# A change to a kernel

A Trainium2 kernel in raw Bass. Each change is traced through the code before it is run; then its result is given, and at the end why.

## The inputs

From the reference program:

~~~python
D_MODEL = 1024
BATCH = 1
SEQ = 128
DEPTH = 2
DEC_BATCH = 1
DEC_SEQ = 512
PAST_LEN = 256
GRID_W = 64
HEAD_DIM = 64
MIX_W = D_MODEL
H_A = 6
A_W = H_A * HEAD_DIM
H_B = 6
KV_B = 2
B_W = H_B * HEAD_DIM
H_C = 4
DIFF_HD = 32
C_W = H_C * 2 * DIFF_HD
CONV_W = 3
CHUNK = 64
Q_BLOCK = 128
ROPE_THETA = 10000.0
D_FF = 2816
N_EXP = 8
TOP_K = 2
D_FF_E = 1408
N_DENSE = (DEPTH + 1) // 2
N_MOE = DEPTH // 2
EPS = 1e-6
SPLIT_SIZES = (3 * A_W, A_W, 2 * H_A, 2 * H_A, B_W, KV_B * HEAD_DIM, KV_B * HEAD_DIM, C_W, C_W, C_W)
IN_COLS = 3 * A_W + A_W + 4 * H_A + B_W + 2 * KV_B * HEAD_DIM + 3 * C_W
kernel_name = 'hymba_deltanet_gqa_diff_dit_step'
~~~

The reference program's inputs, by name, type and shape:

~~~text
x_prompt: float32 [1, 128, 1024]
x_sample: float32 [1, 512, 1024]
state_delta: float32 [1, 2, 2, 6, 64, 64]
cache_gqa_k: float32 [1, 2, 256, 2, 64]
cache_gqa_v: float32 [1, 2, 256, 2, 64]
cache_diff_k: float32 [1, 2, 256, 4, 2, 32]
cache_diff_v: float32 [1, 2, 256, 4, 64]
c: float32 [1, 1024]
c_ctx: float32 [1024]
ada_w: float32 [2, 1024, 6144]
ada_b: float32 [2, 6144]
norm_mix: float32 [2, 1024]
norm_ffn: float32 [2, 1024]
w_in: float32 [2, 1024, 2968]
conv_w: float32 [2, 3, 1152]
dn_a_log: float32 [2, 2, 6]
dn_dt_bias: float32 [2, 2, 6]
dn_norm: float32 [2, 64]
gqa_q_norm: float32 [2, 64]
gqa_k_norm: float32 [2, 64]
diff_lambda: float32 [2, 4, 32]
diff_norm: float32 [2, 64]
w_out: float32 [2, 1024, 1024]
ffn_w_gu: float32 [1, 1024, 5632]
ffn_w_down: float32 [1, 2816, 1024]
moe_router: float32 [1, 1024, 8]
moe_w_gu: float32 [1, 8, 1024, 2816]
moe_w_down: float32 [1, 8, 1408, 1024]
final_norm: float32 [1024]
~~~

## The kernel

This version passes the check below. Parts that the changes do not touch are left out, as marked.

~~~python
import math
from contextlib import ExitStack, contextmanager
import numpy as np
import concourse.bass as bass
from concourse import mybir
F32 = mybir.dt.float32
I32 = mybir.dt.int32
U32 = mybir.dt.uint32
F32R = mybir.dt.float32r
ACT = mybir.ActivationFunctionType
ALU = mybir.AluOpType
AX = mybir.AxisListType
P = 128
D = 1024
KC = D // P
T = 640
NT = T // P
# ... lines 18 to 26 left out
PAST = 256
HB, KVB = 6, 2
HC, DHC = 4, 32
# ... lines 30 to 33 left out
RMAX = 2 * T // BLK + NE - 1
EPS = 1e-6
STREAMS = ((0, P), (P, T))
HALVES = ((0, T // 2), (T // 2, T))
PIECES = ((0, P, 0, 0), (P, T // 2, 0, 1), (T // 2, T, 1, 1))
# ... lines 39 to 45 left out
    def __call__(self, ins, wait=True):
# ... lines 47 to 51 left out
def stage(nc, names):
    at = nc.next_id()
    sems = {n: nc.alloc_semaphore(f"{n}_{at}") for n in names.split()}
    with nc.Block() as block:
        yield block, sems
    nc.clear_and_free_semaphores(list(sems.values()))
    nc.all_engine_barrier()
# ... lines 59 to 62 left out
class Split:
    def __init__(self, k, scope, name, width, raw_slots, slots, tiles, sources, used=lambda n: ("w_used", n + 1)):
        def sb(n, shape, dt):
            return scope.enter_context(k.nc.sbuf_tensor(f"{n}_{name}", shape, dt))
# ... lines 67 to 88 left out
    def split_hi(self, act, s, n):
# ... lines 90 to 94 left out
        act.copy(self.hi[:, n % self.slots, 0:w], self.raw[:, q, 0:w]).then_inc(s["w_hi"], 1)
# ... lines 96 to 100 left out
class Kernel:
    def __init__(self, nc, i, o, ctx):
        self.nc, self.i, self.o = nc, i, o
        def sb(name, shape, dt=F32):
            return ctx.enter_context(nc.sbuf_tensor(name, shape, dt))
        self.ps = ctx.enter_context(nc.psum_tensor("ps", [P, 8, 512], F32))
        self.xT = sb("xT", [P, KC, T])
# ... lines 108 to 114 left out
        self.ident = self.cst[:, C_ID, :]
# ... lines 116 to 118 left out
    def prologue(self):
        nc, i, ps = self.nc, self.i, self.ps
        NW = 24
        SL = 4
        with ExitStack() as scope:
            def sb(name, shape, dt=F32):
                return scope.enter_context(nc.sbuf_tensor(name, shape, dt))
# ... lines 126 to 131 left out
            with stage(nc, names) as (block, s):
# ... lines 133 to 154 left out
                def _(pe):
                    pe.wait_ge(s["consts_in"], 16)
                    pe.wait_ge(s["rows_in"], 7 * 16)
                    for half, n in ((0, 112), (1, 94)):
                        pe.transpose(ps[:, half, 0:n], rows[0:n, half, :], self.ident[0:n, 0:n]
                                     ).then_inc(s["row_turned"], 1)
                    pe.wait_ge(s["x_in"], 32)
                    for t in range(NT):
                        for g in range(2):
# ... lines 164 to 166 left out
                            for c in range(4):
                                mm = pe.transpose(ps[:, 2 + n % 4, c * P:(c + 1) * P],
                                                  xin[:, t, (4 * g + c) * P:(4 * g + c + 1) * P], self.ident)
                            mm.then_inc(s["x_turned"], 1)
                    pe.wait_ge(s["cond"], 1)
                    for n in range(NW + 1):
# ... lines 173 to 180 left out
                        if n:
                            pe.wait_ge(s["mod_row"], n)
                            for m in range(4):
                                o = (4 * (n - 1) + m) * 2
                                mm = pe.transpose(ps[:, 6, o:o + 2], modr[:, (n - 1) % 2, m * P:(m + 1) * P], self.ident[0:2, 0:2])
                            mm.then_inc(s["mod_col"], 1)
                @block.scalar
                def _(act):
# ... lines 189 to 192 left out
                    for n in range(NW):
# ... lines 194 to 196 left out
                        act.copy(modr[:, n % 2, :], ps[0:2, n % 2, :]).then_inc(s["mod_row"], 1)
# ... lines 198 to 223 left out
    def norm_programs(self, s, sq, rstd, mul, add, h=None, parts=None):
        ps, xT = self.ps, self.xT
# ... lines 226 to 228 left out
        def act_rest(act):
            act.wait_ge(s["ms"], 2)
            act.activation(rstd, rstd, ACT.Sqrt).then_inc(s["root"], 1)
            for k in range(KC):
# ... lines 233 to 236 left out
                if parts:
                    act.wait_ge(s["moved"], 2 * k + 2)
                    act.copy(parts[0][:, k], sq[:, k]).then_inc(s["n_hi"], 1)
# ... lines 240 to 264 left out
    def norm(self, mul, add, h):
        nc = self.nc
        with ExitStack() as scope:
            sq = scope.enter_context(nc.sbuf_tensor(f"sq_{nc.next_id()}", [P, KC, T], F32))
            rstd = scope.enter_context(nc.sbuf_tensor(f"rstd_{nc.next_id()}", [P, T], F32))
            with stage(nc, self.NORM) as (block, s):
# ... lines 271 to 282 left out
    def mixer(self, l):
        nc, i, ps = self.nc, self.i, self.ps
        with ExitStack() as scope:
            def sb(name, shape, dt=F32):
                return scope.enter_context(nc.sbuf_tensor(f"{name}_{l}", shape, dt))
# ... lines 288 to 290 left out
            with ExitStack() as s2:
# ... lines 292 to 294 left out
                with ExitStack() as s3:
                    hi, lo = (s3.enter_context(nc.sbuf_tensor(f"h_{n}_{l}", [P, KC, T], F32R)) for n in ("hi", "lo"))
# ... lines 297 to 306 left out
            self.mhi, self.mlo = sb("mixed_hi", [P, KC, T], F32R), sb("mixed_lo", [P, KC, T], F32R)
            self.out_proj(l)
    def in_proj(self, l, hhi, hlo):
        nc, i, ps, tm = self.nc, self.i, self.ps, self.tm
# ... lines 311 to 313 left out
        PADW = T + 4
        at = (1, 131)
        with ExitStack() as scope:
            def sb(name, shape, dt=F32):
                return scope.enter_context(nc.sbuf_tensor(f"{name}_{l}", shape, dt))
# ... lines 319 to 325 left out
            sq, rstd = room[:, 0:KC * T].rearrange("p (c t) -> p c t", c=KC), room[:, KC * T:(KC + 1) * T]
            with stage(nc, names) as (block, s):
# ... lines 328 to 341 left out
                def _(pe):
# ... lines 343 to 358 left out
                    for tile in range(9, 17):
                        n, half = divmod(tile - 9, 2)
                        pe.wait_ge(s["w_lo"], tile + 1)
                        for t in range(NT):
# ... lines 363 to 370 left out
                            if half:
                                c = NT * (n - 1) + t
                                if 0 <= c < 9:
# ... lines 374 to 376 left out
                                    for u in range(NT):
                                        x0 = 0 if u == 0 else 130 + (u - 1) * P
                                        mm = pe.transpose(ps[:, 5 + u // 4, (u % 4) * P:(u % 4 + 1) * P],
                                                          pad[:, c, x0:x0 + P], self.ident)
                                    mm.then_inc(s["turned"], 1)
                @block.scalar
                def _(act):
# ... lines 384 to 386 left out
                    for c in range(9):
                        ws.split_hi(act, s, c + 1)
                        act.wait_ge(s["w_used"], c + 1)
                        act.copy(pad[:, c + 1, at[0]:at[0] + P], ps[:, 2 * (c % 4), 0:P])
                        act.copy(pad[:, c + 1, at[1]:at[1] + T // 2 - P], ps[:, 2 * (c % 4), P:T // 2]).then_inc(s["fm_act"], 1)
                    for q in range(20):
# ... lines 393 to 396 left out
                        act.copy(tm[:, t, n * TMT:(n + 1) * TMT], ps[:, t, 0:TMT]).then_inc(s["tm_out"], 1)
# ... lines 398 to 404 left out
                def _(dve):
# ... lines 406 to 409 left out
                    for c in range(9):
                        ws.split_lo(dve, s, c + 1)
                        dve.wait_ge(s["w_used"], c + 1)
                        dve.tensor_copy(pad[:, c + 1, at[1] + T // 2 - P:at[1] + 4 * P], ps[:, 2 * (c % 4) + 1, 0:T // 2]
# ... lines 414 to 444 left out
    def delta_prep(self, l):
        nc, i, ps, tm, qkv, bg = self.nc, self.i, self.ps, self.tm, self.qkv, self.bg
        with ExitStack() as scope:
            def sb(name, shape, dt=F32):
                return scope.enter_context(nc.sbuf_tensor(f"{name}_{l}", shape, dt))
# ... lines 450 to 455 left out
            with stage(nc, "par_in chain expd lnd neg g_done rooted qk_done turned kq_out cum eg_out half") as (block, s):
# ... lines 457 to 519 left out
                def _(pe):
# ... lines 521 to 527 left out
                    for t in range(NT):
# ... lines 529 to 531 left out
                        for pr in range(3):
                            for j, h0 in enumerate((HA, 0)):
                                n = 2 * pr + j
                                mm = pe.transpose(ps[:, 2 * (t % 2) + n // 4, (n % 4) * P:(n % 4 + 1) * P],
                                                  qkv[:, t, h0 + 2 * pr:h0 + 2 * pr + 2, :], self.ident)
                        mm.then_inc(s["turned"], 1)
    def delta_scan(self, l):
        nc, i, ps, qkv, bg = self.nc, self.i, self.ps, self.qkv, self.bg
        kqT, eg = self.kqT, self.eg
        W = HA * P
        with ExitStack() as scope:
            def sb(name, shape, dt=F32):
                return scope.enter_context(nc.sbuf_tensor(f"{name}_{l}", shape, dt))
            XT = sb("XT", [P, NT, 2, HA, P])
            AT = sb("AT", [P, NT, 2, HA, P])
            with ExitStack() as inner:
# ... lines 548 to 556 left out
                with stage(nc, "gu dm dexp kq kq_out mt xt0 ms y y_out p xt xturn x_out chain") as (block, s):
# ... lines 558 to 565 left out
                    def _(pe):
# ... lines 567 to 589 left out
                        for t in range(NT):
                            for lev in range(NLEV):
# ... lines 592 to 610 left out
                                if lev < NLEV - 1:
                                    for d in range(2):
# ... lines 613 to 616 left out
                                        for h in range(HA):
                                            mm = pe.transpose(head(in_x[d], h), XT[:, t, d, h], self.ident)
                                        mm.then_inc(s["xturn"], 1)
                    @block.scalar
                    def _(act):
                        def kq_copy(t, par):
# ... lines 623 to 625 left out
                            for j, dst in enumerate((MT[:, t % 2, 1], AT[:, t, 1])):
                                act.copy(dst[:, par:HA:2], forming.rearrange("p (i j n) -> p j i n", i=3, j=2)[:, j]
# ... lines 628 to 637 left out
                        for t in range(NT):
                            for lev in range(NLEV):
                                n = t * L + lev - 1
                                if lev:
                                    for d in range(2):
                                        act.wait_ge(s["y"], 2 * n + d + 1)
                                        act.copy(flat(Y[:, d]), in_y[d]).then_inc(s["y_out"], 1)
                                if lev < NLEV - 1:
                                    for d in range(2):
                                        act.wait_ge(s["xturn"], 2 * (n + 1) + d + 1)
                                        act.copy(flat(X[:, d]), in_x[d]).then_inc(s["x_out"], 1)
# ... lines 649 to 665 left out
                    def _(dve):
# ... lines 667 to 672 left out
                        def form(t, d):
# ... lines 674 to 684 left out
                            dve.tensor_tensor(XT[:, t, d], bcast_mid(self.ident, HA), XT[:, t, d], ALU.subtract
# ... lines 686 to 706 left out
            S = sb("S", [P, 2, 2, 3, 2 * HD])
# ... lines 708 to 718 left out
            with stage(nc, names) as (block, s):
# ... lines 720 to 741 left out
                def _(pe):
# ... lines 743 to 757 left out
                    for n0 in range(0, len(steps), 2):
                        for n in (n0, n0 + 1):
                            read_state(n)
                        for n in (n0, n0 + 1):
# ... lines 762 to 767 left out
                        for n in (n0, n0 + 1):
# ... lines 769 to 780 left out
                def _(dve):
# ... lines 782 to 784 left out
                    for n0 in range(0, len(steps), 2):
                        for n in (n0, n0 + 1):
# ... lines 787 to 791 left out
                        for n in (n0, n0 + 1):
# ... lines 793 to 797 left out
                        for n in (n0, n0 + 1):
# ... lines 799 to 802 left out
                        for n in (n0, n0 + 1):
# ... lines 804 to 808 left out
                            else:
                                first = n0 < 6
# ... lines 811 to 826 left out
    def attention(self, l):
        nc, i, ps, tm, mixed, oC, gdiff = self.nc, self.i, self.ps, self.tm, self.mixed, self.oC, self.gdiff
        lam_init = 0.8 - 0.6 * math.exp(-0.3 * l)
        NK = KEYS // P
        NC2 = 2 * HC
        V1 = HD + 1
        RB, RC = HD, 3 * DHC
        with ExitStack() as scope:
            def sb(name, shape, dt=F32):
                return scope.enter_context(nc.sbuf_tensor(f"{name}_{l}", shape, dt))
            qB = sb("qB", [P, HB, T], F32R)
            kB = sb("kB", [P, KVB, KEYS], F32R)
            kBlo = sb("kB_lo", [P, KVB, KEYS], F32R)
            qC = sb("qC", [P, NC2, T], F32R)
            kC = sb("kC", [P, NC2, KEYS], F32R)
            vB = sb("vB", [P, NK, KVB, V1])
            vC = sb("vC", [P, NK, HC, V1])
            nlam = sb("nlam", [P, 1])
            with ExitStack() as inner:
# ... lines 846 to 865 left out
                def source(item, kind):
                    what, t = item
                    d = (HD, DHC)[kind]
                    if what == "cache":
                        q, k = None, (ckB, ckC)[kind][:, t]
                    elif kind == 0:
# ... lines 872 to 875 left out
                def key0(item):
                    what, t = item
# ... lines 878 to 880 left out
                with stage(nc, names) as (block, s):
                    @block.sync
                    def _(sp):
# ... lines 884 to 893 left out
                        for u in range(2):
                            sp.dma_start(vB[:, 1 + u, :, 0:HD], i["cache_gqa_v"][0, l, u * P:(u + 1) * P]).then_inc(s["cache_in"], 16)
                            sp.dma_start(vC[:, 1 + u, :, 0:HD], i["cache_diff_v"][0, l, u * P:(u + 1) * P]).then_inc(s["cache_in"], 16)
# ... lines 897 to 906 left out
                    def _(pool):
                        for a in (slB[:, :, HD:HD + 2], skC[:, :, RC:RC + 2]):
                            pool.memset(a.bitcast(F32), 1.0).then_inc(s["ones"], 1)
                        for v, c0, n in ((vB, VB0, KVB), (vC, VC0, HC)):
                            pool.memset(v[:, :, :, HD:V1], 1.0).then_inc(s["v_in"], 1)
                            for t in range(NT):
                                kt = 0 if t == 0 else t + 2
                                pool.tensor_copy(v[:, kt, :, 0:HD], tm[:, t, c0:c0 + n * HD].rearrange("p (h d) -> p h d", d=HD)
# ... lines 915 to 924 left out
                    def _(dve):
                        chain = Chain(dve, s["chain"])
                        def split_lo(n):
                            for kind, (sq_, sk_hi, sk_lo) in enumerate((
                                    (sqB[:, :, 1], skB[:, :, 0], slB[:, :, 0:HD]),
                                    (sqC[:, :, 1], skC[:, :, 0:DHC], skC[:, :, 2 * DHC:3 * DHC]))):
                                q, k = source(items[n], kind)
                                dve.wait_ge(s["hi"], 2 * n + kind + 1)
                                last = dve.tensor_tensor(sk_lo, k, sk_hi.bitcast(F32), ALU.subtract)
                                if q is not None:
                                    q_hi = (sqB[:, :, 0], sqC[:, :, 0])[kind]
                                    last = dve.tensor_tensor(sq_, q, q_hi.bitcast(F32), ALU.subtract)
# ... lines 937 to 953 left out
                        for t in range(NT):
# ... lines 955 to 957 left out
                            for kind, (x0, hd, tab) in enumerate(((QB0, HD, 0), (QC0, DHC, 128)) if t else ()):
# ... lines 959 to 970 left out
                                dve.wait_ge(s["gate"], 6 * (t - 1) + 3 * kind + 3)
                                dve.tensor_tensor(x, ta, tb, ALU.add).then_inc(s["roped"], 1)
                                dve.wait_ge(s["roped"], 2 * (t - 1) + kind + 1)
                            split_lo(t + 1)
                        split_lo(NT + 1)
                        dve.wait_ge(s["lexp"], 1)
                        chain(dve.tensor_tensor(nlam[:], ls[:, 1:2], ls[:, 0:1], ALU.subtract))
                        chain(dve.tensor_scalar(nlam[:], nlam[:], -lam_init, None, ALU.add))
                        chain(dve.tensor_scalar(gdiff[:], gdiff[:], 1.0 - lam_init, None, ALU.mult))
                    @block.scalar
                    def _(act):
                        def split_hi(n):
                            what, t = items[n]
                            if what == "new":
                                act.wait_ge(s["roped" if t else "normed"], 2 * t if t else 1)
                            for kind, (sq_, sk_) in enumerate((
                                    (sqB[:, :, 0].unsqueeze(2), skB[:]),
                                    (sqC[:, :, 0:3:2], skC[:, :, 0:2 * DHC].rearrange("p h (u d) -> p h u d", u=2)))):
                                q, k = source(items[n], kind)
                                if n:
                                    act.wait_ge(s["turned"], 2 * (n - 1) + kind + 1)
                                last = act.copy(sk_, k.unsqueeze(2).to_broadcast(sk_.shape))
                                if q is not None:
                                    last = act.copy(sq_, q.unsqueeze(2).to_broadcast(sq_.shape))
                                last.then_inc(s["hi"], 1)
                        def evac(n):
                            what, t = items[n]
                            k0 = key0(items[n])
                            bank = [ps[:, b, :].rearrange("p (n q) -> p n q", q=P) for b in range(7)]
                            act.wait_ge(s["turned"], 2 * n + 1)
                            if what == "new":
                                act.copy(qB[:, 0:4, t * P:(t + 1) * P], bank[0])
                                act.copy(qB[:, 4:6, t * P:(t + 1) * P], bank[1][:, 0:2])
                            act.copy(kB[:, :, k0:k0 + P], bank[1][:, 2:4])
                            act.copy(kBlo[0:HD + 2, :, k0:k0 + P], bank[2][0:HD + 2, 0:2]).then_inc(s["t_out"], 1)
                            act.wait_ge(s["turned"], 2 * n + 2)
                            for b in range(2):
                                if what == "new":
                                    act.copy(qC[0:RC, 4 * b:4 * b + 4, t * P:(t + 1) * P], bank[3 + b][0:RC])
                                last = act.copy(kC[0:RC + 2, 4 * b:4 * b + 4, k0:k0 + P], bank[5 + b][0:RC + 2])
                            last.then_inc(s["t_out"], 1)
                        act.wait_ge(s["ms"], 1)
                        act.activation(r[:], r[:], ACT.Sqrt).then_inc(s["root"], 1)
                        act.wait_ge(s["ms"], 2)
                        act.activation(ro[:], ro[:], ACT.Sqrt).then_inc(s["root"], 1)
                        act.wait_ge(s["cache_in"], 96)
                        split_hi(0)
                        act.wait_ge(s["lsum"], 1)
                        act.activation(ls[:], ls[:], ACT.Exp).then_inc(s["lexp"], 1)
                        act.activation(tm[:, :, Z0:Z0 + AW], tm[:, :, Z0:Z0 + AW], ACT.Silu).then_inc(s["silu"], 1)
                        for n in range(1, len(items)):
                            split_hi(n)
                            evac(n - 1)
                        evac(len(items) - 1)
                    @block.tensor
                    def _(pe):
                        pe.wait_ge(s["ones"], 2)
                        for n, (what, t) in enumerate(items):
                            new = what == "new"
                            pe.wait_ge(s["lo"], 2 * n + 1)
                            if n:
                                pe.wait_ge(s["t_out"], 2 * n - 1)
                            out = [ps[:, b, :].rearrange("p (n q) -> p n q", q=P) for b in range(7)]
                            for h in range(HB if new else 0):
                                pe.transpose(out[h // 4][:, h % 4], sqB[:, h].rearrange("p u d -> p (u d)").bitcast(F32), self.ident)
                            for g in range(KVB):
                                pe.transpose(out[1][:, 2 + g], skB[:, g].rearrange("p u d -> p (u d)").bitcast(F32), self.ident)
                            for g in range(KVB):
                                mm = pe.transpose(out[2][0:HD + 2, g], slB[:, g].bitcast(F32), self.ident)
                            mm.then_inc(s["turned"], 1)
                            pe.wait_ge(s["lo"], 2 * n + 2)
                            if n:
                                pe.wait_ge(s["t_out"], 2 * n)
                            for h in range(NC2 if new else 0):
                                pe.transpose(out[3 + h // 4][0:RC, h % 4], sqC[:, h].rearrange("p u d -> p (u d)").bitcast(F32), self.ident)
                            for h in range(NC2):
                                mm = pe.transpose(out[5 + h // 4][0:RC + 2, h % 4], skC[:, h].bitcast(F32), self.ident)
                            mm.then_inc(s["turned"], 1)
            units = [("B", h, 0) for h in range(HB)] + [("C", h, m) for h in range(HC) for m in range(2)]
            NU, NKL = len(units), (PAST + 4 * P) // P
            PW = NKL * 4 * P + P
            pT = tm[:].rearrange("p t n -> p (t n)")[:, 0:2 * PW].rearrange("p (u n) -> p u n", u=2)
            qBx = sb("qB_hi_max", [P, 2, T], F32R)
            mx = sb("max", [P, 2, NT])
# ... lines 1055 to 1066 stand in the diff
                    for u in range(HB):
                        if u >= 2:
                            pool.wait_ge(s["ring_in"], score_item(u - 2, NKL) + 1)
                        pool.tensor_copy(qBx[0:HD, u % 2, :], qB[0:HD, u, :]).then_inc(s["q_hi"], 1)
                    if l == 0:
                        pool.memset(zero[:], 0.0).then_inc(s["zeroed"], 1)
                if l == 0:
                    @block.sync
                    def _(sp):
                        sp.wait_ge(s["zeroed"], 1)
                        n = 0
                        for slots in (self.slots_h, self.slots_y):
                            for r in range(slots.shape[0] // BLK):
                                sp.dma_start(slots[r * BLK:(r + 1) * BLK].rearrange("(p a) d -> p (a d)", a=2), zero[:]
                                             ).then_inc(s["filled"], 16)
                                n += 1
                        sp.wait_ge(s["filled"], 16 * n)
                @block.tensor
                def _(pe):
                    def scores(u, t):
                        kind, h, m = units[u]
                        n = NT * u + t
                        if n >= 2:
                            pe.wait_ge(s["smax"], n - 1)
                        k0, k1 = (0, P) if t == 0 else (P, KEYS)
                        qs = slice(t * P, (t + 1) * P)
                        for a in range(k0, k1, 512):
                            b = min(a + 512, k1)
                            out = ps[:, 2 * (n % 2) + (a - k0) // 512, 0:b - a]
                            if kind == "B":
                                pe.matmul(out, qB[:, h, qs], kB[:, h // 3, a:b], start=True, stop=False)
                                mm = pe.matmul(out, qB[0:HD, h, qs], kBlo[0:HD, h // 3, a:b], start=False, stop=True)
                            else:
                                c = 2 * h + m
                                mm = pe.matmul(out, qC[0:RC, c, qs], kC[0:RC, c, a:b], start=True, stop=True)
                        mm.then_inc(s["scores"], 1)
                    def turn_max(u):
                        rows = (RB if units[u][0] == "B" else RC) + 2
                        pe.wait_ge(s["nmax"], 2 * u + 2)
                        for j, tiles in enumerate((range(1, NT), range(1))):
                            item = max_item(u) + j
                            if item >= 2:
                                pe.wait_ge(s["ring_out"], item - 1)
                            for n, t in enumerate(tiles):
                                mm = pe.transpose(ps[0:rows, 4 + item % 2, n * P:(n + 1) * P],
                                                  mrow[:, u % 2, t, 0:rows].bitcast(F32), self.ident)
                            mm.then_inc(s["ring_in"], 1)
                    def key_major(u, k):
                        kind, h, m = units[u]
                        item = score_item(u, k)
                        pe.wait_ge(s["ring_out"], item - 1 if k else max_item(u) + 2)
                        ks = slice(P * (k + 1), P * (k + 2)) if k < NKL else slice(0, P)
                        qs = slice(P, T) if k < NKL else slice(0, P)
                        out = ps[:, 4 + item % 2, 0:(4 * P if k < NKL else P)]
                        if kind == "B":
                            if k == 0:
                                pe.wait_ge(s["q_hi"], u + 1)
                            pe.matmul(out, kB[:, h // 3, ks], qB[:, h, qs], start=True, stop=False)
                            mm = pe.matmul(out, kBlo[0:RB + 2, h // 3, ks], qBx[0:RB + 2, u % 2, qs], start=False, stop=True)
                        else:
# ... lines 1127 to 1158 stand in the diff
                            turn_max(u + 1)
                @block.vector
                def _(dve):
                    chain = Chain(dve, s["chain"])
                    def maxima(u):
                        kind, h, m = units[u]
                        for t in range(NT):
                            n = NT * u + t
                            dve.wait_ge(s["scores"], n + 1)
                            sc = ps[:, 2 * (n % 2):2 * (n % 2) + 2, :].rearrange("p b n -> p (b n)")[:, 0:(NKL * P if t else P)]
                            dve.tensor_reduce(mx[:, u % 2, t:t + 1], sc, AX.X, ALU.max).then_inc(s["smax"], 1)
                        dve.wait_ge(s["smax"], NT * (u + 1))
                        if u >= 2:
                            dve.wait_ge(s["ring_in"], max_item(u - 2) + 2)
                        c = RB if kind == "B" else RC
                        dve.tensor_scalar(mrow[:, u % 2, :, c], mx[:, u % 2], -1.0, None, ALU.mult).then_inc(s["nmax"], 1)
                        dve.wait_ge(s["nmax"], 2 * u + 1)
                        dve.scalar_tensor_tensor(out=mrow[:, u % 2, :, c + 1], in0=mx[:, u % 2], scalar=-1.0,
                                                 in1=mrow[:, u % 2, :, c].bitcast(F32), op0=ALU.mult, op1=ALU.subtract
# ... lines 1178 to 1185 stand in the diff
                            chain(dve.tensor_scalar(inv, inv, nlam[:, 0:1], None, ALU.mult))
                        dst = mixed[:, :, AW + h * HD:AW + (h + 1) * HD] if kind == "B" else oc1[:] if m else oC[:, :, h]
                        dve.tensor_tensor(dst, po[:, :, 0:HD], bcast_last(inv, HD), ALU.mult).then_inc(s["o_out"], 1)
                        if m:
                            dve.wait_ge(s["o_out"], u + 1)
# ... lines 1191 to 1201 stand in the diff
                        kind, h, m = units[u]
                        r0 = RB if kind == "B" else RC
                        q = qBx[:, u % 2] if kind == "B" else qC[:, 2 * h + m]
                        for j, (a, b) in enumerate(((P, T), (0, P))):
# ... lines 1206 to 1211 stand in the diff
                        scale = HD ** -0.5 if kind == "B" else DHC ** -0.5
                        if u >= 2:
                            act.wait_ge(s["pv"], u - 1)
                        for k in range(NKL + 1):
                            item = score_item(u, k)
                            n = 4 * P if k < NKL else P
# ... lines 1218 to 1225 stand in the diff
            def sb(name, shape, dt=F32):
                return scope.enter_context(nc.sbuf_tensor(f"{name}_{l}", shape, dt))
            dsq = sb("d_sq", [P, NT, HC, HD])
            dr = sb("d_r", [P, NT, HC])
            w = self.i["w_out"][l].rearrange("(c p) n -> p c n", p=P)
            ws = Split(self, scope, f"out_{l}", KC * P, 3, 2, range(KC), lambda m: [(w[:, :, m * P:(m + 1) * P], KC)])
            with stage(nc, "chain ms root o_done turned hi lo added " + ws.names) as (block, s):
                mc = mixed[:, :, 2 * AW:D].rearrange("p t (h d) -> p t h d", d=HD)
                @block.vector
                def _(dve):
                    chain = Chain(dve, s["chain"])
                    chain(dve.tensor_tensor(dsq[:], oC, oC, ALU.mult))
                    chain(dve.tensor_reduce(dr[:], dsq[:], AX.X, ALU.add))
                    dve.tensor_scalar(dr[:], dr[:], 1.0 / HD, EPS, ALU.mult, ALU.add).then_inc(s["ms"], 1)
                    dve.wait_ge(s["root"], 1)
                    chain(dve.reciprocal(dr[:], dr[:]))
                    for t in range(NT):
                        chain(dve.tensor_tensor(oC[:, t], oC[:, t], bcast_last(dr[:, t, :], HD), ALU.mult))
                        dve.tensor_tensor(mc[:, t], oC[:, t], bcast_mid(gdiff[:], HC), ALU.mult).then_inc(s["o_done"], 1)
                    ws.split_lo(dve, s, 0)
                    for n in range(2 * NT):
                        t, g = divmod(n, 2)
                        dve.wait_ge(s["hi"], n + 1)
                        dve.tensor_tensor(self.mlo[:, 4 * g:4 * g + 4, t * P:(t + 1) * P], ps[:, n % 8, :].rearrange("p (c q) -> p c q", c=4),
                                          self.mhi[:, 4 * g:4 * g + 4, t * P:(t + 1) * P].bitcast(F32), ALU.subtract).then_inc(s["lo"], 1)
                    for m in range(KC):
                        if m + 1 < KC:
                            ws.split_lo(dve, s, m + 1)
                        self.add_chunk(dve, s, l, 2, m, m + 1)
                @block.scalar
                def _(act):
                    act.wait_ge(s["ms"], 1)
                    act.activation(dr[:], dr[:], ACT.Sqrt).then_inc(s["root"], 1)
                    for m in range(2):
                        ws.split_hi(act, s, m)
                    for n in range(2 * NT):
                        t, g = divmod(n, 2)
                        act.wait_ge(s["turned"], n + 1)
                        act.copy(self.mhi[:, 4 * g:4 * g + 4, t * P:(t + 1) * P], ps[:, n % 8, :].rearrange("p (c q) -> p c q", c=4)
                                 ).then_inc(s["hi"], 1)
                    for m in range(2, KC):
                        ws.split_hi(act, s, m)
                @block.sync
                def _(sp):
                    for m in range(KC):
                        ws.load(sp, s, m)
                @block.tensor
                def _(pe):
                    for n in range(2 * NT):
                        t, g = divmod(n, 2)
                        if n >= 8:
                            pe.wait_ge(s["lo"], n - 7)
                        if g:
                            pe.wait_ge(s["o_done"], t + 1)
                        for c in range(4):
                            mm = pe.transpose(ps[:, n % 8, c * P:(c + 1) * P], mixed[:, t, (4 * g + c) * P:(4 * g + c + 1) * P], self.ident)
                        mm.then_inc(s["turned"], 1)
                    pe.wait_ge(s["lo"], 2 * NT)
                    for m in range(KC):
                        pe.wait_ge(s["w_lo"], m + 1)
                        if m >= 4:
                            pe.wait_ge(s["added"], len(PIECES) * (m - 3))
                        for k in range(KC):
                            for n, (wt, x) in enumerate(((ws.hi, self.mhi), (ws.hi, self.mlo), (ws.lo, self.mhi))):
                                for j, (a, b) in enumerate(HALVES):
                                    mm = pe.matmul(ps[:, 2 * (m % 4) + j, 0:b - a], wt[:, m % 2, k * P:(k + 1) * P], x[:, k, a:b],
                                                   start=(k == 0 and n == 0), stop=(k == KC - 1 and n == 2))
                        mm.then_inc(s["w_used"], 1)
    def add_chunk(self, dve, s, l, gate, m, used):
        dve.wait_ge(s["w_used"], used)
        for a, b, half, j in PIECES:
            x = self.xT[:, m, a:b]
            a0 = HALVES[half][0]
            dve.scalar_tensor_tensor(out=x, in0=self.ps[:, 2 * (m % 4) + half, a - a0:b - a0], scalar=self.mod[:, l, gate, m, j:j + 1],
                                     in1=x, op0=ALU.mult, op1=ALU.add).then_inc(s["added"], 1)
    def moe(self, l):
        nc, i, ps = self.nc, self.i, self.ps
        slots_h, slots_y = self.slots_h, self.slots_y
        with ExitStack() as outer:
            def sbo(name, shape, dt=F32):
# ... lines 1306 to 1308 left out
            self.hT = sbo("h_moe", [P, KC, T])
# ... lines 1310 to 1314 left out
    def route(self, pos, w, meta):
        nc, i, ps = self.nc, self.i, self.ps
        with ExitStack() as scope:
            def sb(name, shape, dt=F32):
                return scope.enter_context(nc.sbuf_tensor(name, shape, dt))
# ... lines 1320 to 1334 left out
            with stage(nc, "w_in io mm chain diff expd both count turned h_act h_dve slots scattered") as (block, s):
# ... lines 1336 to 1340 left out
                def _(pe):
# ... lines 1342 to 1347 left out
                    for n in range(2 * NT):
# ... lines 1349 to 1351 left out
                        for c in range(4):
                            mm = pe.transpose(ps[:, 2 + n % 6, c * P:(c + 1) * P], self.hT[:, 4 * g + c, t * P:(t + 1) * P], self.ident)
# ... lines 1354 to 1361 left out
                def _(act):
                    act.wait_ge(s["diff"], 1)
                    act.activation(e[:], e[:], ACT.Exp).then_inc(s["expd"], 1)
                    for t in range(NT):
                        act.wait_ge(s["turned"], 2 * t + 1)
                        act.copy(htok[:, t, 0:512], ps[:, 2 + (2 * t) % 6, :]).then_inc(s["h_act"], 1)
                @block.vector
                def _(dve):
# ... lines 1370 to 1384 left out
                    dve.tensor_tensor(both[:], oh[:, 0], oh[:, 1], ALU.add).then_inc(s["both"], 1)
# ... lines 1386 to 1395 left out
                    for q in range(1, -(-T // BLK)):
# ... lines 1397 to 1426 left out
    def rounds(self, meta):
        nc, i, ps = self.nc, self.i, self.ps
# ... lines 1429 to 1436 left out
        with ExitStack() as scope:
            def sb(name, shape, dt=F32):
                return scope.enter_context(nc.sbuf_tensor(name, shape, dt))
# ... lines 1440 to 1459 left out
            with stage(nc, names) as (block, s):
# ... lines 1461 to 1488 left out
                def _(pe):
# ... lines 1490 to 1492 left out
                    def turn(r, quarters):
                        pe.wait_ge(s["blk_in"], 16 * r + 16)
                        for n in quarters:
# ... lines 1496 to 1498 left out
                            for c in range(4):
                                mm = pe.transpose(ps[:, TB[n], c * P:(c + 1) * P], hblk[:, a, (c0 + c) * P:(c0 + c + 1) * P], self.ident)
# ... lines 1501 to 1534 left out
                def _(act):
                    rounds = act.value_load(meta[0:1, RMAX + 1:RMAX + 2], min_val=1, max_val=RMAX)
                    act.nop().then_inc(s["y_act"], 2)
                    def take_block(r):
                        for n in range(4):
# ... lines 1540 to 1543 left out
                            act.copy(hhi[:, c0:c0 + 4, a * P:(a + 1) * P], ps[:, TB[n], :].rearrange("p (c q) -> p c q", c=4)
                                     ).then_inc(s["h_hi"], 1)
                    def split(r, j, down):
                        q = j % SL
                        part = slice(GU, W3) if down else slice(0, GU)
                        act.wait_ge(s[f"raw{q}"], 48 * (loads[q] * r + j // SL + 1))
                        act.wait_ge(s["dn" if down else "gu"], 11 * r + last[q] + 1 if j < SL else 11 * r + 11 + j - SL + 1)
                        act.copy(whi[:, q, part], raw[:, q, part]).then_inc(s["hi_d" if down else "hi_u"], 1)
# ... lines 1552 to 1555 left out
                    with act.Fori(0, rounds) as r:
                        for j in range(FC):
# ... lines 1558 to 1565 left out
                            act.copy(ahi[:, j % 2, :], sg[:, j % 2, :]).then_inc(s["a_hi"], 1)
# ... lines 1567 to 1577 left out
                        for half in range(2):
                            act.copy(y[:, 0, 512 * half:512 * half + 512], ps[:, 4 + half, :]).then_inc(s["y_act"], 1)
                @block.vector
                def _(dve):
# ... lines 1582 to 1590 left out
                    def split(r, j, down):
                        q = j % SL
                        part = slice(GU, W3) if down else slice(0, GU)
                        dve.wait_ge(s["hi_d" if down else "hi_u"], 11 * r + j + 1)
                        dve.tensor_tensor(wlo[:, q, part], raw[:, q, part], whi[:, q, part].bitcast(F32), ALU.subtract
# ... lines 1596 to 1633 left out
    def combine(self, l, pos, w):
        nc, i, ps = self.nc, self.i, self.ps
        with ExitStack() as scope:
            y1 = scope.enter_context(nc.sbuf_tensor("y_first", [P, NT, D], F32))
            y2 = scope.enter_context(nc.sbuf_tensor("y_second", [P, NT, D], F32))
            with stage(nc, "first scaled summed turned added " + " ".join(f"g{t}" for t in range(NT))) as (block, s):
# ... lines 1640 to 1673 left out
                def _(pe):
                    for n in range(2 * NT):
# ... lines 1676 to 1679 left out
                        for c in range(4):
                            mm = pe.transpose(ps[:, n % 8, c * P:(c + 1) * P], y1[:, t, (4 * g + c) * P:(4 * g + c + 1) * P], self.ident)
                        mm.then_inc(s["turned"], 1)
    def ffn(self, l):
        nc, i, ps = self.nc, self.i, self.ps
# ... lines 1685 to 1693 left out
        with ExitStack() as scope:
            def sb(name, shape, dt=F32):
                return scope.enter_context(nc.sbuf_tensor(f"{name}_{l}", shape, dt))
            hhi, hlo = sb("ffn_h_hi", [P, KC, T], F32R), sb("ffn_h_lo", [P, KC, T], F32R)
            sq, rstd = sb("sq", [P, KC, T]), sb("rstd", [P, T])
            ahi, alo = sb("act_hi", [P, FC, T], F32R), sb("act_lo", [P, FC, T], F32R)
            sg = sb("silu_g", [P, 2, T])
            ws = Split(self, scope, f"ffn_{l}", 2 * KC * P, 2, 2, tiles, sources)
            with stage(nc, "silu prod a_hi a_lo added " + ws.names + " " + self.NORM) as (block, s):
# ... lines 1703 to 1743 left out
                def _(act):
# ... lines 1745 to 1747 left out
                    for q, (e, n) in enumerate(tiles):
                        if q + 1 < len(tiles):
                            ws.split_hi(act, s, q + 1)
                        if n < FC:
# ... lines 1752 to 1758 left out
                            act.copy(ahi[:, n, :], sg[:, n % 2, :]).then_inc(s["a_hi"], 1)
# ... lines 1760 to 1780 left out
    def store(self):
        nc, ps = self.nc, self.ps
        with ExitStack() as scope:
            y = scope.enter_context(nc.sbuf_tensor("y_out", [P, NT, D], F32))
            with stage(nc, "turned out_act out_dve stored") as (block, s):
                @block.tensor
                def _(pe):
                    for n in range(2 * NT):
# ... lines 1789 to 1791 left out
                        for c in range(4):
                            mm = pe.transpose(ps[:, n % 8, c * P:(c + 1) * P], self.hT[:, 4 * g + c, t * P:(t + 1) * P], self.ident)
                        mm.then_inc(s["turned"], 1)
                @block.scalar
                def _(act):
                    for t in range(NT):
                        act.wait_ge(s["turned"], 2 * t + 1)
                        act.copy(y[:, t, 0:512], ps[:, (2 * t) % 8, :]).then_inc(s["out_act"], 1)
# ... lines 1800 to 1812 left out
def build_program(nc, i, o, stop=None):
    with ExitStack() as ctx:
# ... lines 1815 to 1822 left out
        with nc.sbuf_tensor("h_final", [P, KC, T], F32) as k.hT:
# ... lines 1824 to 1859 left out
def kernel(**inputs):
# ... lines 1861 to 1866 left out
    for name, a in given.items():
        arrays[f"in_{name}"] = a
        ins[name] = nc.dram_tensor(f"in_{name}", a.shape, mybir.dt.from_np(a.dtype), kind="ExternalInput").ap()
    for name, shape in _OUTS.items():
        outs[name] = nc.dram_tensor(f"out_{name}", shape, F32, kind="ExternalOutput").ap()
# ... lines 1872 to 1874 left out
~~~

## The check

Each version is built for the chip and then run in the instruction-level simulator with its race detector on. The run must end, and the outputs must be finite and agree with the reference within bounds. A version can fail by a data race, a semaphore race, a deadlock, NaN or inf, wrong values, a read of memory that it has not written, or a refusal by the build. The simulator fills memory that was never written with NaN and refuses most reads of bytes that still belong to an earlier tile.

## Change 1, to the kernel above

~~~diff
--- before.py
+++ after.py
@@ -1055,12 +1055,14 @@
             mrow = sb("max_split", [P, 2, NT, RC + 2], F32R)
             rs = sb("sum_inverse", [P, 2, NT])
             oc1 = sb("second_map", [P, NT, HD])
+            oT = sb("out_turned", [V1, 2, T])
+            OB, XB = 6, 7
             zero = sb("zeros", [P, 2 * D])
             def max_item(u):
                 return 9 * u
             def score_item(u, k):
                 return 9 * u + 2 + k
-            with stage(nc, "scores smax nmax chain ring_in ring_out q_hi pv o_out zeroed filled cleared") as (block, s):
+            with stage(nc, "scores smax nmax chain ring_in ring_out q_hi pv o_sb o_turned o_out zeroed filled cleared") as (block, s):
                 @block.gpsimd
                 def _(pool):
                     pool.memset(mrow[:].bitcast(F32), 0.0).then_inc(s["cleared"], 1)
@@ -1127,32 +1129,41 @@
                             c = 2 * h + m
                             mm = pe.matmul(out, kC[0:RC + 2, c, ks], qC[0:RC + 2, c, qs], start=True, stop=True)
                         mm.then_inc(s["ring_in"], 1)
-                    def weigh(u, part):
+                    def weigh(u, k):
                         kind, h, m = units[u]
-                        if part == 0:
+                        v, g = (vB, h // 3) if kind == "B" else (vC, h)
+                        if k == 0:
                             pe.wait_ge(s["ring_out"], score_item(u, NKL) + 1)
-                            if u >= 2:
-                                pe.wait_ge(s["o_out"], u - 1)
-                        v, g = (vB, h // 3) if kind == "B" else (vC, h)
-                        todo = [(0, NKL, 0)] + [(t, k, k + 1) for t in range(1, NT) for k in range(NKL)]
-                        n0, n1 = 0 if part == 0 else 4 * part + 1, 4 * part + 5
-                        for t, k, kt in todo[n0:n1]:
-                            p0 = k * 4 * P + (0 if t == 0 else (t - 1) * P)
-                            mm = pe.matmul(ps[:, 6 + u % 2, t * V1:(t + 1) * V1], pT[:, u % 2, p0:p0 + P], v[:, kt, g, :],
-                                           start=(t == 0 or k == 0), stop=(t == 0 or k == NKL - 1))
-                        if part == 5:
+                            if u:
+                                pe.wait_ge(s["o_sb"], u)
+                        p0 = k * 4 * P
+                        mm = pe.matmul(ps[0:V1, OB, :], v[:, k + 1, g, :], pT[:, u % 2, p0:p0 + 4 * P],
+                                       start=(k == 0), stop=(k == NKL - 1))
+                        if k == NKL - 1:
+                            p0 = NKL * 4 * P
+                            mm = pe.matmul(ps[0:V1, XB, 0:P], v[:, 0, g, :], pT[:, u % 2, p0:p0 + P], start=True, stop=True)
                             mm.then_inc(s["pv"], 1)
+                    def turn_out(u):
+                        pe.wait_ge(s["o_sb"], u + 1)
+                        if u:
+                            pe.wait_ge(s["o_out"], u)
+                        for t in range(NT):
+                            mm = pe.transpose(ps[:, XB, P + t * V1:P + (t + 1) * V1], oT[:, u % 2, t * P:(t + 1) * P],
+                                              self.ident[0:V1, 0:V1])
+                        mm.then_inc(s["o_turned"], 1)
                     for t in range(NT):
                         scores(0, t)
                     turn_max(0)
-                    for u in range(NU + 1):
+                    for u in range(NU + 2):
                         for k in range(NKL):
                             if u + 1 < NU and k < NT:
                                 scores(u + 1, k)
-                            if u:
+                            if 0 < u <= NU:
                                 weigh(u - 1, k)
                             if u < NU:
                                 key_major(u, k)
+                            if k == 2 and u >= 2:
+                                turn_out(u - 2)
                         if u < NU:
                             key_major(u, NKL)
                         if u + 1 < NU:
@@ -1178,8 +1189,8 @@
                                                  ).then_inc(s["nmax"], 1)
                     def out(u):
                         kind, h, m = units[u]
-                        dve.wait_ge(s["pv"], u + 1)
-                        po = ps[:, 6 + u % 2, 0:NT * V1].rearrange("p (t d) -> p t d", d=V1)
+                        dve.wait_ge(s["o_turned"], u + 1)
+                        po = ps[:, XB, P:P + NT * V1].rearrange("p (t d) -> p t d", d=V1)
                         inv = rs[:, u % 2]
                         chain(dve.reciprocal(inv, po[:, :, HD]))
                         if m:
@@ -1191,11 +1202,11 @@
                             chain(dve.tensor_tensor(oC[:, :, h], oC[:, :, h], oc1[:], ALU.add))
                     dve.wait_ge(s["cleared"], 1)
                     maxima(0)
-                    for u in range(NU + 1):
+                    for u in range(NU + 2):
                         if u + 1 < NU:
                             maxima(u + 1)
-                        if u:
-                            out(u - 1)
+                        if u >= 2:
+                            out(u - 2)
                 @block.scalar
                 def _(act):
                     def max_rows(u):
@@ -1206,6 +1217,12 @@
                             item = max_item(u) + j
                             act.wait_ge(s["ring_in"], item + 1)
                             act.copy(q[r0:r0 + 2, a:b], ps[r0:r0 + 2, 4 + item % 2, 0:b - a]).then_inc(s["ring_out"], 1)
+                    def bring_out(u):
+                        act.wait_ge(s["pv"], u + 1)
+                        if u >= 2:
+                            act.wait_ge(s["o_turned"], u - 1)
+                        act.copy(oT[:, u % 2, P:T], ps[0:V1, OB, :])
+                        act.copy(oT[:, u % 2, 0:P], ps[0:V1, XB, 0:P]).then_inc(s["o_sb"], 1)
                     max_rows(0)
                     for u in range(NU):
                         kind, h, m = units[u]
@@ -1218,8 +1235,11 @@
                             act.wait_ge(s["ring_in"], item + 1)
                             act.activation(pT[:, u % 2, k * 4 * P:k * 4 * P + n], ps[:, 4 + item % 2, 0:n], ACT.Exp, scale=scale
                                            ).then_inc(s["ring_out"], 1)
+                        if u:
+                            bring_out(u - 1)
                         if u + 1 < NU:
                             max_rows(u + 1)
+                    bring_out(NU - 1)
     def out_proj(self, l):
         nc, ps, mixed, oC, gdiff = self.nc, self.ps, self.mixed, self.oC, self.gdiff
         with ExitStack() as scope:
~~~

### Trace

1. The hunks in diff order.
 - Hunk 1: new SBUF tile `oT` [65, 2, 640] F32, constants `OB, XB = 6, 7`, semaphores `o_sb`, `o_turned`.
 - Hunk 2 (PE): `weigh` becomes value-stationary, writing `ps[0:V1, 6, :]` and `ps[0:V1, 7, 0:P]`. `turn_out` writes `ps[:, 7, 128:453]`. The outer loop runs to `NU + 2`. The old wait on `o_out` leaves `weigh`.
 - Hunk 3 (DVE `out`): waits `o_turned`, reads bank 7 columns 128 to 452.
 - Hunk 4 (DVE loop): `out(u - 2)`, to `NU + 2`.
 - Hunk 5 (ACT): new `bring_out` copies banks 6 and 7 into `oT`.
 - Hunk 6 (ACT loop): `bring_out(u - 1)` before `max_rows(u + 1)`, and a last one after the loop.

2. Space. `oT` adds 2*640*4 = 5120 bytes per partition. The constants' size and `tm`'s width are left out, so the total cannot be formed. The visible tiles of this part (qB 15360, kB and kBlo 14336, qC 20480, kC 28672, vB and vC 10920, qBx 5120, mrow 3920, zero 8192, oc1 1280) come to about 106 KiB. With `xT` 20480, `mixed` 20480 and a `tm` of some 36 KB the sum stays near 191 KiB of 208. No overflow is shown.

3. Operands of the new matmul. The stationary `v[:, k + 1, g, :]` is [128, 65] F32 and the moving `pT` slice is [128, 512] F32. The output is 65 partitions by 512 fp32, one full bank. The X matmul writes 65 by 128. The transpose takes `oT[:, u % 2, t*P:(t+1)*P]` [65, 128] with a 65x65 identity and gives [128, 65]; columns run to 128 + 325 = 453, below 512. All are legal.

4. Values. The old tuple `(t, k, k + 1)` read `p0 = k*4*P + (t-1)*P`. The new one reads all four tiles at `k*4*P` with `v[:, k+1]`, the same pairing. Stream 0 used `kt = 0` at `NKL*4*P = 3072`, and so does the X matmul. `bring_out` puts bank 6 in `oT[.., P:T]` and bank 7 in `0:P`, so tile t lies at `t*P`. Row 64 holds the sums and lands in column 64, read as `po[:, :, HD]`. This is consistent.

5. Accumulate bits. Bank 6 holds one group at a time: `start` at k = 0, `stop` at k = 5, with no other bank 6 writer between. In bank 7 the X matmul has `start=True`, and the transposes never add, so cleared bits harm nothing. Data of the turned columns survives, because only bits are cleared.

6. Does anything deadlock? Trip u = 1: `weigh(0, 0)` waits ring_out >= 9, supplied by ACT trip 0. `pv` reaches 1 at k = 5. ACT trip 1 takes its seven exps, then `bring_out(0)` waits pv >= 1, sets o_sb = 1, then runs `max_rows(2)`. Trip u = 2: `weigh(1, 0)` waits o_sb >= 1, and `turn_out(0)` at k = 2 waits o_sb >= 1. DVE trip 2 runs `maxima(3)`, needing scores(3, 0..4) from PE trip 2, then `out(0)`.
 Middle trip u = 7: `turn_out(5)` waits o_out >= 5, given by `out(4)` in DVE trip 6, whose o_turned >= 5 came in PE trip 6. `scores(8, k)` needs smax from `maxima(8)`, which DVE starts after `out(4)`. `bring_out(6)` waits o_turned >= 5, from `turn_out(4)` in PE trip 6.
 End: PE trip 14 does `weigh(13)` and `turn_out(12)`, ACT does `bring_out(13)` after its loop (pv >= 14, o_turned >= 12), PE trip 15 does `turn_out(13)`, DVE trip 15 does `out(13)`. The counts close, with no cycle.

7. Reuse of `oT`, `pT` and bank 6. `bring_out(u)` overwrites slot u % 2 after o_turned >= u - 1, so `turn_out(u - 2)` is finished. `pT` is still guarded by `act.wait_ge(s["pv"], u - 1)`, and pv rides on the last matmul that reads it; PE matmuls complete in program order by the Trainium skill's TensorE page. Bank 6: `weigh(u, 0)` waits o_sb >= u, after both copies on the in-order ACT queue. All closed.

8. Bank 7, PE against ACT. The X matmul of unit u follows o_sb >= u; `turn_out(u)` follows o_sb >= u + 1, and the next ACT read needs pv >= u + 2, which comes later on PE. Closed.

9. Bank 7, PE against DVE. `turn_out(u)` waits o_out >= u, so the transposes follow `out(u - 1)`. The other PE writer is the X matmul in `weigh(u, 5)`. What orders it behind `out(u - 1)`? In trip 2, `turn_out(0)` ends at k = 2 and raises o_turned to 1. DVE then runs `out(0)`, reading `ps[:, 7, 128:453]`. PE goes on: k = 3, 4, then `weigh(1, 5)` writes `ps[0:65, 7, 0:128]`.
 Waits on PE in between: `scores(3, 3)` and `scores(3, 4)` wait smax >= 17 and 18, both given inside `maxima(3)`, before `out(0)`. `key_major(2, k)` waits ring_out only, given by ACT, which waits on no DVE result there. `weigh` waits only at k = 0, on ring_out and o_sb. The removed `pe.wait_ge(s["o_out"], u - 1)` has no replacement before this write. The next o_out wait is `turn_out(1)` in trip 3. So nothing orders the write with the read.

10. Does it count, since columns 0:128 and 128:453 are disjoint? The Trainium skill's PSUM page says a TensorE write and a VectorE access to the same bank and 32-partition quadrant at once raise PSUM_COLLISION, disjoint columns included, and that guards must be by bank. Partitions 0 to 64 are shared. The old code alternated whole banks 6 and 7 under o_out, so the hazard is new.
 Is overlap likely? In trip 14 there is no `maxima`: DVE enters `out(12)` as soon as `turn_out(12)` ends, and PE has three 512-column matmuls before the X matmul. In trips 2 to 12 `out` starts only after `scores(u+1, 4)` is reduced, close in time to the X matmul at k = 5. Overlap is plausible in many trips.

11. Bank 7, ACT against DVE. `bring_out(1)` in ACT trip 2 waits pv >= 2 and reads bank 7; `out(0)` may still be reading it. Its o_turned wait applies only for u >= 2 and covers PE. `max_rows(3)` comes afterwards, so its link to nmax does not help. This is a second unordered pair, read against read, which the same page also counts as a collision.

12. Weighing. Values, counts, slots and legality hold. The fault is bank 7 shared by the X matmul and the turned output, with no edge from `out(u - 1)` to `weigh(u, 5)` or to `bring_out(u)`. No bytes overlap, so the forecast depends on the check counting bank conflicts, which its text includes among data races. The expected first failure is a PSUM bank conflict on bank 7 in the attention stage; if it goes unflagged, the version should pass.

Verdict before the run: it fails with a data race (chance of passing: 35 in 100).

### Result

The version failed with a data race.

~~~text
PsumBankConflict: PSUM bank conflict (core 0): DVE READ(ps) and the earlier PE WRITE(ps) both use PSUM bank 7, partitions 0-31, and nothing orders them: the earlier instruction is PE instruction #2977 and engine DVE is only synchronized with PE instructions through #2972.
Prior Instruction I-5758 :  PE Matmult out=[dt.float32@ps_set+3584:[[4096, 65], [1, 128]]] in=[dt.float32@tm_0_set+6272:[[9080, 128], [1, 128]], dt.float32@vB_0_set:[[910, 128], [1, 65]]] start_tensor_calc=True stop_tensor_calc=True tile_size=(128, 128) tile_position=(0, 0)  update:S[pv_5517]++1
Current Instruction I-6450 : DVE Reciprocal wait:S[o_turned_5517]>=1 out=[dt.float32@sum_inverse_0_set:[[10, 128], [1, 5]]] in=[dt.float32@ps_set+3776:[[4096, 128], [65, 5]]]  update:S[chain_5517]++1
~~~

## Trying a fix

Step 9 found this: the write is unit 1's X matmul (slot 1, 3200 + 3072 = 6272), the read `out(0)`'s reciprocal at 3584 + 128 + 64 = 3776. PE #2972 is the last matmul of `scores(3, 4)`. The write needs `o_out` >= u, which also closes step 11's pair through `pv`.

~~~diff
--- before.py
+++ after.py
@@ -1142,4 +1142,6 @@
                         if k == NKL - 1:
                             p0 = NKL * 4 * P
+                            if u:
+                                pe.wait_ge(s["o_out"], u)
                             mm = pe.matmul(ps[0:V1, XB, 0:P], v[:, 0, g, :], pT[:, u % 2, p0:p0 + P], start=True, stop=True)
                             mm.then_inc(s["pv"], 1)
~~~

The X matmul of unit u now follows the last bank 7 read of `out(u - 1)`, and `bring_out(u)` follows that matmul through `pv`. The new wait could deadlock, but `out(u - 1)` needs only `scores(u + 2, 0..4)` and `turn_out(u - 1)`, all issued by k = 4 of the same trip. `out(u)` cannot raise `o_out` early, since `turn_out(u)` comes later on PE. A hidden later fault is the remaining risk; passing is likely. Chance of passing: 91 in 100.

The patched version passed the check.

The run confirms the order on bank 7 and that the wait does not deadlock; the patched version was not run on a chip. The patch cures the fault and gives up overlap of the bank 7 reads of `out(u - 1)` with PE's work from the X matmul on. `turn_out`'s own `o_out` wait is now redundant. "needs only" is too narrow: `maxima(u + 2)` also waits `ring_in` >= `max_item(u) + 2`, raised earlier by `turn_max(u)`.

## Why change 1 failed

The deciding rule is the Trainium skill's PSUM page: engines must be kept apart by bank and 32-partition quadrant, not by address. Before the change, units alternated whole banks through `6 + u % 2`, and `weigh` waited for `o_out` >= u - 1 before reusing one.

A chip would be exposed too when the accesses overlap in time: the page measured PSUM_COLLISION and wrong reads for disjoint columns (this kernel: not run on one).

The trace in hindsight. The forecast was right, and step 9 decided it: it named the writer, reader and bank that the message reports. Step 10 supplied the bank-and-quadrant rule. Step 2 is false in "the sum stays near 191 KiB": the listed tiles (108280 bytes), `xT`, `mixed`, `tm` (9080*4) and `oT` give 190680 bytes, 186.2 KiB; it also leaned on left-out sizes. Step 12 is false in "which its text includes among data races": the check's text lists a data race and names no bank conflict. The result settles step 12's doubt that disjoint columns might go unflagged. Step 11's second pair, ACT copy against DVE read on bank 7, is unordered in the failing version but not named by the message.

To carry over. When a change puts two kinds of result in one PSUM bank, list every engine's access to that bank and check that semaphores order, directly or through other engines, each cross-engine pair that shares a 32-partition quadrant, reads against reads included, even where columns are disjoint. Where a wait that guarded a bank is removed, check that other waits still order the accesses that it kept apart.
